# A change to a kernel

A Trainium2 kernel in raw Bass. Each change is traced through the code before it is run; then its result is given, and at the end why.

## The inputs

From the reference program:

~~~python
D_MODEL = 1024
BATCH = 1
SEQ = 1024
DEPTH = 1
DEC_BATCH = 8
DEC_SEQ = 16
PAST_LEN = 1024
CHUNK = 64
WINDOW = 128
HEAD_DIM = 64
N_HEADS_A = D_MODEL // (2 * HEAD_DIM)
N_KV_A = 2
GQA_GROUP = N_HEADS_A // N_KV_A
N_HEADS_B = D_MODEL // (2 * HEAD_DIM)
DK_B = 64
DV_B = 64
Q_A = N_HEADS_A * HEAD_DIM
KV_A = N_KV_A * HEAD_DIM
W_B = N_HEADS_B * DK_B
V_B = N_HEADS_B * DV_B
IN_WIDTH = Q_A + 2 * KV_A + 2 * W_B + 2 * V_B
SPLITS = (Q_A, Q_A + KV_A, Q_A + 2 * KV_A, Q_A + 2 * KV_A + W_B,
          Q_A + 2 * KV_A + 2 * W_B, Q_A + 2 * KV_A + 2 * W_B + V_B)
MIX_WIDTH = Q_A + V_B
N_EXPERTS = 16
N_GROUPS = 4
EXPERTS_PER_GROUP = N_EXPERTS // N_GROUPS
TOP_K = 2
D_EXPERT = D_MODEL // 2
RMS_EPS = 1e-6
NEG_INF = -1e30
kernel_name = 'hymba_swa_sink_hgrn2_grouped_moe_stream_step'
_drawn_inputs = setup_inputs
def setup_inputs(seed: int = 0) -> dict:
    key = jax.random.key(seed)
    ks = jax.random.split(key, 24)
    f32 = jnp.float32
    R = min(WINDOW, PAST_LEN)
    def nrm(k, shape, scale):
        return jax.random.normal(k, shape, f32) * scale
    return {
        'x_prompt': nrm(ks[0], (BATCH, SEQ, D_MODEL), 1.0),
        'x_sample': nrm(ks[1], (DEC_BATCH, DEC_SEQ, D_MODEL), 1.0),
        'cache_k': nrm(ks[2], (DEPTH, DEC_BATCH, R, N_KV_A, HEAD_DIM), 1.0),
        'cache_v': nrm(ks[3], (DEPTH, DEC_BATCH, R, N_KV_A, HEAD_DIM), 1.0),
        'state_hgrn': nrm(ks[4], (DEPTH, DEC_BATCH, N_HEADS_B, DK_B, DV_B), 0.5),
        'c_prompt': nrm(ks[5], (BATCH, D_MODEL), 1.0),
        'c_sample': nrm(ks[6], (DEC_BATCH, D_MODEL), 1.0),
        'w_ada': nrm(ks[7], (DEPTH, D_MODEL, 6 * D_MODEL), 0.5 * D_MODEL ** -0.5),
        'b_ada': nrm(ks[8], (DEPTH, 6 * D_MODEL), 0.02),
        'ln1': 1.0 + nrm(ks[9], (DEPTH, D_MODEL), 0.02),
        'ln2': 1.0 + nrm(ks[10], (DEPTH, D_MODEL), 0.02),
        'w_in': nrm(ks[11], (DEPTH, D_MODEL, IN_WIDTH), D_MODEL ** -0.5),
        'q_norm': 1.0 + nrm(ks[12], (DEPTH, HEAD_DIM), 0.02),
        'k_norm': 1.0 + nrm(ks[13], (DEPTH, HEAD_DIM), 0.02),
        'sinks': nrm(ks[14], (DEPTH, N_HEADS_A), 1.0),
        'lb_param': nrm(ks[15], (DEPTH, N_HEADS_B * DK_B), 0.5),
        'o_norm': 1.0 + nrm(ks[16], (DEPTH, DV_B), 0.02),
        'w_out': nrm(ks[17], (DEPTH, MIX_WIDTH, D_MODEL), MIX_WIDTH ** -0.5),
        'w_router': nrm(ks[18], (D_MODEL, N_EXPERTS), D_MODEL ** -0.5),
        'router_bias': nrm(ks[19], (N_EXPERTS,), 0.01),
        'w_e_gate': nrm(ks[20], (DEPTH, N_EXPERTS, D_MODEL, D_EXPERT), D_MODEL ** -0.5),
        'w_e_up': nrm(ks[21], (DEPTH, N_EXPERTS, D_MODEL, D_EXPERT), D_MODEL ** -0.5),
        'w_e_down': nrm(ks[22], (DEPTH, N_EXPERTS, D_EXPERT, D_MODEL), D_EXPERT ** -0.5),
    }
def setup_inputs(seed=0):
    import zlib
    import numpy as np
    out = dict(_drawn_inputs(seed))
    spreads = {}
    factors = {'ln1': 2.814,
     'q_norm': 22.847,
     'k_norm': 2.798,
     'sinks': 25.248,
     'o_norm': 5.174,
     'cache_v': 4.403,
     'ln2': 6.901,
     'router_bias': 3.51}
    for name, (base, spread) in spreads.items():
        noise = np.random.default_rng([zlib.crc32(name.encode()), seed]).standard_normal(out[name].shape)
        drawn = base * np.exp(spread * noise) if base else spread * noise
        out[name] = __import__('jax').numpy.asarray(drawn.astype(out[name].dtype))
    for name, factor in factors.items():
        out[name] = (out[name] * factor).astype(out[name].dtype)
    return out
~~~

## The kernel

This version passes the check below. Parts that the changes do not touch are left out, as marked.

~~~python
from contextlib import ExitStack
import concourse.bass as bass
from concourse import mybir
F32 = mybir.dt.float32
F32R = mybir.dt.float32r
I32 = mybir.dt.int32
ALU = mybir.AluOpType
ACT = mybir.ActivationFunctionType
AX_X = mybir.AxisListType.X
P = 128
D = 1024
KC = D // P
TP = 8
NT = TP + 1
NB = 8
L = 16
HD = 64
NKV = 2
G = 4
QW = 512
# ... lines 21 to 24 left out
NE = 16
# ... lines 26 to 37 left out
def bc(ap, axis, n):
    ap = ap.unsqueeze(axis)
    shape = list(ap.shape)
    shape[axis] = n
    return ap.to_broadcast(shape)
def last_bc(ap, n):
    return ap.to_broadcast(list(ap.shape)[:-1] + [n])
# ... lines 45 to 62 left out
CUM, EK, KB, QB = range(4)
# ... lines 64 to 74 left out
def stream_layer(nc, x, cond, cache_k, cache_v, state_in, w_ada, b_ada, ln1, ln2, w_in, q_norm, k_norm,
                 sinks, o_norm, w_out, w_router, router_bias, w_gate, w_up, w_down,
                 y, k_prompt, v_prompt, s_prompt, k_sample, v_sample, s_sample):
    d = dict(
# ... lines 79 to 81 left out
        h2=nc.dram_tensor("h2_d", (TABLE, D), F32).ap())
    top = ExitStack()
    with top:
        def sb(ctx, name, shape, dt=F32):
            return ctx.enter_context(nc.sbuf_tensor(name, shape, dt))
# ... lines 87 to 89 left out
            psum=top.enter_context(nc.psum_tensor("psum", [P, 8, 512], F32)), ident=sb(top, "ident", [P, P]),
# ... lines 91 to 111 left out
def load_expert(sp, b, d, e, par, after_gu=None, after_dn=None):
# ... lines 113 to 121 left out
def projection(nc, b, d, x, cond, w_ada, b_ada, ln1, ln2, w_in, q_norm, k_norm, o_norm, k_prompt, v_prompt, k_sample, v_sample):
    psum, ident, level_mask, s_const = b["psum"], b["ident"], b["level_mask"], b["s_const"]
    feat_d, tok_d, mod_rows_d, out_gate_d = d["feat"], d["tok"], d["mod_rows"], d["out_gate"]
    X0, J0, ADA, TURN = 0, 2, 6, 7
    with ExitStack() as ctx:
        def sb(name, shape, dt=F32):
            return ctx.enter_context(nc.sbuf_tensor("p_" + name, shape, dt))
# ... lines 129 to 149 left out
        eps, ss, rs = sb("eps", [P, 1]), sb("ss", [P, 1]), sb("rs", [P, 1])
# ... lines 151 to 373 left out
        def _(act):
# ... lines 375 to 379 left out
            def norm(t):
                act.wait_ge(x_loaded[t % 2], 16 * (t // 2 + 1))
                if t:
                    act.wait_ge(s["x_normed"], t)
                a(z[:, :, :].rearrange("p a n -> p (a n)"), x_in[:, t % 2, :], ACT.Square, accum_out=ss[:, :]).then_inc(s["x_squared"], 1)
                act.wait_ge(s["x_squared"], t + 1)
                link = Chain(act, s["x_rs"], 2 * t)
                link(a(rs[:, :], ss[:, :], ACT.Ln, scale=1.0 / D, bias=eps[:, :]))
                link(a(rs[:, :], rs[:, :], ACT.Exp, scale=-0.5))
                a(x_in[:, t % 2, :], x_in[:, t % 2, :], ACT.Copy, scale=rs[:, 0:1]).then_inc(s["x_normed"], 1)
# ... lines 390 to 570 left out
OUT_A, OUT_B, M0, M1, M2, M3, PJ0, PJ1 = range(8)
def sampling(nc, b, d, sinks, cache_k, cache_v, state_in, s_sample):
    psum, ident, mix_s = b["psum"], b["ident"], b["mix_p"][:, 1, :, :]
    KS = WIN + L
    BP = NB // 2
    FIRST_LEVEL = LEVELS.index(L // 2)
    NL = len(LEVELS) - FIRST_LEVEL
    with ExitStack() as ctx:
        def sb(name, shape, dt=F32):
            return ctx.enter_context(nc.sbuf_tensor("s_" + name, shape, dt))
# ... lines 581 to 587 left out
        state = sb("state", [P, 4, NB, HD])
# ... lines 589 to 602 left out
        score = sb("score", [P, NKV, BP, KS])
        top_s, neg_top, sink_e = (sb(n, [P, NKV, BP]) for n in ("top_s", "neg_top", "sink_e"))
        den, rec = sb("den", [P, NKV, BP]), sb("rec", [P, NKV, BP])
        pc_t = sb("pc_t", [P, 8, P])
        pn_t = sb("pn_t", [L, 8, P])
        o_a = sb("o_a", [P, BP, NKV, HD])
        exp_b, k_d, kd_tok, o_n = (sb(n, [P, QW]) for n in "exp_b k_d kd_tok o_n".split())
# ... lines 610 to 612 left out
        pair = sb("pair", [P, 2, 4, P])
# ... lines 614 to 619 left out
        o_sq = sb("o_sq", [P, 8, HD])
        o_ss, o_rs = sb("o_ss", [P, 8]), sb("o_rs", [P, 8])
# ... lines 622 to 630 left out
        def f4(ap):
            return ap.rearrange("p (c t) -> p c t", t=P)
# ... lines 633 to 692 left out
        def _(pe):
# ... lines 694 to 719 left out
            def level(i):
                pe.wait_ge(s["lv_ready"], i + 1)
                if i == 0:
                    pe.wait_ge(s["pair_clear"], 1)
                else:
                    pe.wait_ge(s["pair_ready"], i)
                for h in range(8):
                    r = slice((h % 2) * HD, (h % 2 + 1) * HD)
                    c = h // 2
                    last = pe.matmul(psum[:, PJ0 + h % 2, c * HD:(c + 1) * HD], k_l[r, i, c * P:(c + 1) * P],
                                     q_l[r, i, c * HD:(c + 1) * HD], start=True, stop=True)
                    if h >= 6:
                        last.then_inc(s["lv_mm"], 1)
# ... lines 733 to 774 left out
            for n in range(NB):
                for h in range(8):
# ... lines 777 to 780 left out
                    if n == NB - 1 and h >= 6:
                        last.then_inc(s["ob_mm"], 1)
            for bp in range(BP):
                last = pe.transpose(psum[:, OUT_A, bp * P:(bp + 1) * P], o_a[:, bp, :, :].rearrange("p k d -> p (k d)"), ident[:, :])
            last.then_inc(s["oa_turned"], 1)
# ... lines 786 to 790 left out
        def _(act):
            a = nc.scalar.activation
            def split(ks):
                act.wait_ge(s["w_out_loaded"], 3 * 16)
                for k in ks:
                    a(w_oh[:, k, :], w_raw[:, k, :], ACT.Copy).then_inc(s["wh_ready"], 1)
# ... lines 797 to 802 left out
            a(cache_t[:, :, :], psum[:, M0:M0 + 2, :].rearrange("p a (n t) -> p (a n) t", t=P), ACT.Copy).then_inc(s["cache_t_ready"], 1)
            act.wait_ge(s["qk_turned"], 1)
            a(q_t[:, :, :].rearrange("p n (g l) -> p g n l", g=G), psum[:, M2, :].rearrange("p (g n l) -> p g n l", g=G, l=L), ACT.Copy)
            a(k_new_t[:, :], psum[:, M3, 0:P], ACT.Copy).then_inc(s["qt_ready"], 1)
            for i in range(NL):
                act.wait_ge(s["gap_ready"], i + 1)
                a(gap[:, i, :], gap[:, i, :], ACT.Exp).then_inc(s["gap_exp"], 1)
            a(exp_b[:, :], cum, ACT.Exp).then_inc(s["expb_ready"], 1)
            act.wait_ge(s["kgap_ready"], 1)
            a(k_d[:, :], k_d[:, :], ACT.Exp).then_inc(s["kexp_ready"], 1)
            split(range(0, 2))
            act.wait_ge(s["top_ready"], 2)
            for n in range(8):
                kv, bp = n // BP, n % BP
                a(score[:, kv, bp, :], score[:, kv, bp, :], ACT.Exp, bias=neg_top[:, kv, bp:bp + 1],
                  accum_out=den[:, kv, bp:bp + 1])
            a(sink_e[:, :, :], sink_e[:, :, :], ACT.Exp).then_inc(s["probs_ready"], 1)
            act.wait_ge(s["pc_turned"], 1)
            a(pc_t[:, :, :], psum[:, M0:M0 + 2, :].rearrange("p a (n t) -> p (a n) t", t=P), ACT.Copy).then_inc(s["pt_ready"], 1)
            a(pn_t[:, :, :], psum[0:L, M2:M2 + 2, :].rearrange("p a (n t) -> p (a n) t", t=P), ACT.Copy).then_inc(s["pt_ready"], 1)
            split(range(2, 5))
            act.wait_ge(s["kd_turned"], 1)
            a(kd_tok[:, :], psum[:, OUT_B, :], ACT.Copy).then_inc(s["kdt_ready"], 1)
            split(range(5, KC))
            act.wait_ge(s["ob_mm"], 2)
            a(o_sq[:, :, :].rearrange("p (a c) d -> p a (c d)", a=2), psum[:, PJ0:PJ0 + 2, 0:4 * HD], ACT.Square).then_inc(s["osq_ready"], 1)
            act.wait_ge(s["oss_ready"], 1)
            inverse_root(o_ss[:, :], o_rs[:, :], HD, Chain(act, s["o_rs"]))
            act.wait_ge(s["oa_turned"], 1)
# ... lines 832 to 837 left out
        def _(dve):
# ... lines 839 to 858 left out
            dve.wait_ge(s["feat_loaded"], 16)
# ... lines 860 to 866 left out
            dve.tensor_tensor(by_request(k_d[:, :]), last_bc(by_request(cum)[:, :, L - 1:L], L),
                              by_request(e_k), ALU.add).then_inc(s["kgap_ready"], 1)
            dve.wait_ge(s["score_mm"], 2)
# ... lines 870 to 878 left out
            dve.tensor_scalar(neg_top[:, :, :], top_s[:, :, :], -1.0, None, ALU.mult).then_inc(s["top_ready"], 1)
            dve.tensor_tensor(sink_e[:, :, :], bc(sink[:, :], 2, BP), top_s[:, :, :], ALU.subtract).then_inc(s["top_ready"], 1)
            split(range(0, 2))
            dve.wait_ge(s["diag_mm"], 2)
            dve.tensor_tensor(pair[:, :, :, :].rearrange("p a h t -> p (a h) t"),
                              psum[:, PJ0:PJ0 + 2, :].rearrange("p a (h t) -> p (a h) t", t=P),
                              bc(ident[:, :], 1, 8), ALU.mult).then_inc(s["pair_clear"], 1)
            for i in range(NL):
                h = LEVELS[FIRST_LEVEL + i]
                dve.wait_ge(s["gap_exp"], i + 1)
# ... lines 889 to 891 left out
            dve.wait_ge(s["pair_clear"], 1)
# ... lines 893 to 901 left out
            dve.wait_ge(s["probs_ready"], 1)
# ... lines 903 to 905 left out
            dve.wait_ge(s["pv_mm"], 1)
            dve.tensor_tensor(o_a[:, :, :, :], psum[:, OUT_A, :].rearrange("p (k n d) -> p n k d", k=NKV, d=HD),
                              bc(rec[:, :, :].rearrange("p k n -> p n k"), 3, HD), ALU.mult).then_inc(s["oa_ready"], 1)
            split(range(4, KC))
            dve.wait_ge(s["state_mm"], 1)
# ... lines 911 to 914 left out
            dve.tensor_tensor(new, new, psum[:, M0:M0 + 4, :].rearrange("p c (n v) -> p (c n) v", v=HD), ALU.add).then_inc(s["state_ready"], 1)
            dve.wait_ge(s["osq_ready"], 1)
            dve.tensor_reduce(o_ss[:, :], o_sq[:, :, :], AX_X, ALU.add).then_inc(s["oss_ready"], 1)
# ... lines 918 to 924 left out
def mixing(nc, b, d, x, sinks, s_prompt):
    psum, ident, logit = b["psum"], b["ident"], b["logit"]
    OA, OB, M0, M1, S0, S1, W0, W1 = range(8)
    NL = len(LEVELS)
    GAPS = 3
    NU = NT
    with ExitStack() as ctx:
        def sb(name, shape, dt=F32):
            return ctx.enter_context(nc.sbuf_tensor("m_" + name, shape, dt))
# ... lines 934 to 939 left out
        feat, tok = sb("feat", [P, 2, 4, QW]), sb("tok", [P, 2, TOK])
        x_in, x2 = sb("x_in", [P, 2, D]), sb("x2", [P, 2, D])
        xw, h2, h2_t = sb("xw", [P, D]), sb("h2", [P, D]), sb("h2_t", [P, KC, P])
        lhs_h, lhs_l = sb("lhs_h", [P, KC, P], F32R), sb("lhs_l", [P, KC, P], F32R)
        ss, rs, eps = sb("ss", [P, 1]), sb("rs", [P, 1]), sb("eps", [P, 1])
        q_t, k_t = sb("q_t", [P, G, P]), sb("k_t", [P, 2 * P])
        v_sb = sb("v_sb", [P, 2, KW])
        dist = sb("dist", [P, 2, 2 * P])
        sink = sb("sink", [P, NKV * G])
        score = sb("score", [P, G, 2 * P])
        p_t = sb("p_t", [P, 2 * G, P])
        top_s, neg_top, sink_e = (sb(n, [P, G]) for n in ("top_s", "neg_top", "sink_e"))
        den, rec = sb("den", [P, NKV, G]), sb("rec", [P, NKV, G])
        o_a = sb("o_a", [P, G, NKV, HD])
        exp_b, q_e, k_d, kd_tok = (sb(n, [P, QW]) for n in ("exp_b", "q_e", "k_d", "kd_tok"))
# ... lines 955 to 967 stand in the diff
        s = {n: sem(n) for n in names}
        feat_loaded, tok_loaded, x_loaded, x2_stored = ([sem(f"{n}{i}") for i in range(2)]
                                                        for n in ("feat_loaded", "tok_loaded", "x_loaded", "x2_stored"))
        ctx.callback(retire, nc, sems)
        block = ctx.enter_context(nc.Block())
        def f4(ap):
            return ap.rearrange("p (c t) -> p c t", t=P)
        def alone(eng):
            eng.sem_inc(s["waits_alone"], 1)
        def tile_of(u):
            return TP if u == 0 else u - 1
        def rows(t):
            return slice(t * P, (t + 1) * P)
        def mixed(u, half):
            part = slice(4 * half, 4 * half + 4)
            return mix_p[:, (u + 1) % 2, part, :]
        def fts(t, i):
            return feat[:, t % 2, i, :]
        def toks(t, a, n):
            return tok[:, t % 2, a:a + n]
        def table_row(i, u):
            return table[:, i, tile_of(u) // TP, :]
        @block.sync
        def _(sp):
            def load_tile(t):
                if t >= 2:
                    sp.wait_ge(s["lv_mm"], 2 * NL * (t - 1))
                    sp.wait_ge(s["qe_ready"], t - 1)
                    sp.wait_ge(s["kexp_ready"], t - 1)
                sp.dma_start(feat[:, t % 2, :, :].rearrange("p a (c r) -> p (a c) r", r=P),
                             d["feat"][:, :, :, rows(t)].rearrange("p a c r -> p (a c) r")).then_inc(feat_loaded[t % 2], 16)
# ... lines 999 to 1006 left out
            def store(u):
                sp.wait_ge(s["x2_ready"], u + 1)
                sp.dma_start(d["y"][rows(tile_of(u)), :], x2[:, u % 2, :]).then_inc(x2_stored[u % 2], 16)
# ... lines 1010 to 1030 left out
            sp.wait_ge(s["state_ready"], TP + 1)
            for h in range(2):
                sp.dma_start(s_prompt.rearrange("(c h) k v -> h k c v", h=2)[h], state[h * HD:(h + 1) * HD, :, :]).then_inc(s["stored"], 16)
            store_h2(NU - 2)
            store(NU - 1)
            store_h2(NU - 1)
            sp.wait_ge(s["stored"], 2 * 16)
            sp.wait_ge(s["h2_stored"], 16 * NU)
            sp.wait_ge(x2_stored[0], 16 * ((NU + 1) // 2))
            sp.wait_ge(x2_stored[1], 16 * (NU // 2))
        @block.gpsimd
        def _(pool):
            pool.iota(dist[:, 0, :], pattern=[[-1, 2 * P]], base=P, channel_multiplier=1,
                      allow_small_or_imprecise_dtypes=True).then_inc(s["dist_made"], 1)
            def make_gap(t, i):
                n = t * NL + i
                h = LEVELS[i]
                if n >= GAPS:
                    pool.wait_ge(s["lv_mm"], 2 * (n - GAPS + 1))
                c, e = (f.rearrange("p (n two h) -> p n two h", two=2, h=h) for f in (fts(t, CUM), fts(t, EK)))
                g = gap[:, n % GAPS, :].rearrange("p (n two h) -> p n two h", two=2, h=h)
                mid = last_bc(c[:, :, 0, h - 1:h], h)
                pool.tensor_tensor(g[:, :, 0, :], e[:, :, 0, :], mid, ALU.add)
                pool.tensor_tensor(g[:, :, 1, :], c[:, :, 1, :], mid, ALU.subtract).then_inc(s["gap_ready"], 1)
            def weigh(u):
                pool.wait_ge(s["x2_ready"], u + 1)
                if u >= 1:
# ... lines 1058 to 1073 stand in the diff
                    alone(pool)
                    pool.tensor_copy(v_sb[:, 0, :], v_sb[:, 1, :]).then_inc(s["v_moved"], 1)
                    pool.wait_ge(s["v_moved"], t)
# ... lines 1077 to 1082 stand in the diff
                    alone(pool)
                pool.tensor_tensor(q_e[:, :], fts(t, QB), exp_b[:, :], ALU.mult).then_inc(s["qe_ready"], 1)
                for i in range(3, NL):
                    make_gap(t, i)
            weigh(NU - 2)
            weigh(NU - 1)
        @block.tensor
        def _(pe):
            def turn4(dst, src, done):
                for c in range(4):
                    last = pe.transpose(psum[:, dst, c * P:(c + 1) * P], src[:, c * P:(c + 1) * P], ident[:, :])
                last.then_inc(done, 1)
            def fill(u, k):
                if k % 4 == 0:
                    pe.wait_ge(s["lhs_ready"], 2 * u + k // 4 + 1)
                if k == 0 and u:
                    pe.wait_ge(s["x1_ready"], u)
                for n in range(2):
                    cols = slice(n * 512, (n + 1) * 512)
                    wh, wl = w_h[:, k, cols], w_l[:, k, cols]
                    out = psum[:, W0 + n, :]
# ... lines 1104 to 1113 left out
            def logits(u):
# ... lines 1115 to 1117 left out
                last.then_inc(s["logit_mm"], 1)
# ... lines 1119 to 1121 left out
            def scores(t, kv):
                pe.wait_ge(s["qt_ready"], t + 1)
                if kv:
                    pe.wait_ge(s["pt_ready"], t * 2 + 1)
                for g in range(G):
                    last = pe.matmul(psum[:, S0 + g // 2, (g % 2) * 256:(g % 2) * 256 + 256],
                                     q_t[kv * HD:(kv + 1) * HD, g, :], k_t[kv * HD:(kv + 1) * HD, :], start=True, stop=True)
                last.then_inc(s["score_mm"], 1)
            def turn_probs(t, kv):
                pe.wait_ge(s["probs_ready"], t * 2 + kv + 1)
                for n in range(8):
                    last = pe.transpose(psum[:, S0 + n // 4, (n % 4) * P:(n % 4 + 1) * P],
                                        score[:, n // 2, (n % 2) * P:(n % 2 + 1) * P], ident[:, :])
                last.then_inc(s["probs_turned"], 1)
            def values(t, kv):
                pe.wait_ge(s["pt_ready"], t * 2 + kv + 1)
# ... lines 1138 to 1140 left out
                for g in range(G):
                    col = (g * NKV + kv) * HD
                    for half in range(2):
                        last = pe.matmul(psum[:, OA, col:col + HD], p_t[:, 2 * g + half, :],
                                         v_sb[:, half, kv * HD:(kv + 1) * HD], start=(half == 0), stop=(half == 1))
                last.then_inc(s["pv_mm"], 1)
            def level(t, i):
                n = t * NL + i
                pe.wait_ge(s["lv_ready"], n + 1)
                if i == 0:
                    pe.wait_ge(s["pair_clear"], t + 1)
                else:
                    pe.wait_ge(s["pair_ready"], n)
                for h in range(8):
                    r = slice((h % 2) * HD, (h % 2 + 1) * HD)
                    c = h // 2
                    last = pe.matmul(psum[:, M0 + h % 2, c * HD:(c + 1) * HD], gap[r, n % GAPS, c * P:(c + 1) * P],
# ... lines 1158 to 1202 stand in the diff
                level(t, 6)
# ... lines 1204 to 1209 stand in the diff
                for h in range(8):
                    c = h // 2
                    last = pe.matmul(psum[(h % 2) * HD:(h % 2 + 1) * HD, M1, c * HD:(c + 1) * HD],
                                     kd_tok[:, h * HD:(h + 1) * HD], i_b[:, h * HD:(h + 1) * HD], start=True, stop=True)
# ... lines 1214 to 1219 stand in the diff
                              start=(h < 2), stop=False, skip_group_check=True)
                for h in range(8):
                    r = slice((h % 2) * HD, (h % 2 + 1) * HD)
                    c = slice((h // 2) * HD, (h // 2 + 1) * HD)
                    last = pe.matmul(psum[:, OA + h % 2, c], q_e[r, (h // 2) * P:(h // 2 + 1) * P], state[r, h // 2, :],
# ... lines 1225 to 1231 stand in the diff
            turn_ob(TP - 1)
            pe.wait_ge(s["mixb_ready"], TP)
            turn_h2(u - 1)
            for k in range(4, KC):
                fill(u, k)
            logits(u - 1)
            pe.wait_ge(s["logit_ready"], u)
            turn_h2(u)
            logits(u)
        @block.scalar
        def _(act):
            a = nc.scalar.activation
            nc.scalar.preload_act_table_set(LN_EXP)
            def probs(t, kv):
                act.wait_ge(s["top_ready"], t * 2 + kv + 1)
                for g in range(G):
                    a(score[:, g, :], score[:, g, :], ACT.Exp, bias=neg_top[:, g:g + 1], accum_out=den[:, kv, g:g + 1])
                act.wait_ge(s["sinkgap_ready"], t * 2 + kv + 1)
                a(sink_e[:, :], sink_e[:, :], ACT.Exp).then_inc(s["probs_ready"], 1)
            def copy_probs(t, kv):
                act.wait_ge(s["probs_turned"], t * 2 + kv + 1)
                a(p_t[:, :, :], psum[:, S0:S0 + 2, :].rearrange("p a (n t) -> p (a n) t", t=P), ACT.Copy).then_inc(s["pt_ready"], 1)
            def gap_exp(t, i):
                n = t * NL + i
                act.wait_ge(s["gap_ready"], n + 1)
                a(gap[:, n % GAPS, :], gap[:, n % GAPS, :], ACT.Exp).then_inc(s["gap_exp"], 1)
            def high(u, half):
                if u:
                    act.wait_ge(s["lhs_used"], 2 * (u - 1) + half + 1)
                    act.wait_ge(s["mixb_ready" if half else "mixa_ready"], u)
                    alone(act)
                a(lhs_h[:, 4 * half:4 * half + 4, :], mixed(u, half), ACT.Copy).then_inc(s["lhs_h_ready"], 1)
            def keep_ob(t):
                act.wait_ge(s["ob_turned"], t + 1)
                a(mixed(t + 1, 1), f4(psum[:, OB, :]), ACT.Copy).then_inc(s["mixb_ready"], 1)
            def keep_h2(u):
                act.wait_ge(s["h2_turned"], u + 1)
# ... lines 1269 to 1323 stand in the diff
            keep_h2(u - 1)
            norm(u)
            keep_h2(u)
        @block.vector
        def _(dve):
            link = Chain(dve, s["dve_chain"])
            dve.memset(k_t[:, :], 0.0)
            dve.memset(v_sb[:, :, :], 0.0)
            dve.memset(eps[:, :], EPS).then_inc(s["eps_made"], 1)
            dve.wait_ge(s["dist_made"], 1)
            link(dve.scalar_tensor_tensor(out=dist[:, 1, :], in0=dist[:, 0, :], scalar=-1.0, in1=dist[:, 0, :],
                                          op0=ALU.mult, op1=ALU.max))
            dve.memset(dist[0:HD, 1, P + HD:2 * P], FAR)
            link(dve.memset(dist[HD:P, 1, 0:HD], FAR))
            link(dve.tensor_copy(dist[:, 0, :], dist[:, 1, :]))
            link(dve.memset(dist[:, 0, 0:P], FAR))
            dve.memset(state[:, :, :], 0.0).then_inc(s["state_ready"], 1)
            dve.wait_ge(s["state_ready"], 1)
            def rest(u, half):
                dve.wait_ge(s["lhs_h_ready"], 2 * u + half + 1)
                part = slice(4 * half, 4 * half + 4)
                dve.tensor_tensor(lhs_l[:, part, :], mixed(u, half), lhs_h[:, part, :].bitcast(F32), ALU.subtract).then_inc(s["lhs_ready"], 1)
            def decayed(t, i):
                n, h = t * NL + i, LEVELS[i]
                dve.wait_ge(s["gap_exp"], n + 1)
                if n >= 2:
                    dve.wait_ge(s["lv_mm"], 2 * (n - 1))
                second = lambda ap: ap.rearrange("p (n two h) -> p n two h", two=2, h=h)[:, :, 1, :]
                dve.tensor_tensor(q_l[:, i % 2, :].rearrange("p (n h) -> p n h", h=h), second(fts(t, QB)),
                                  second(gap[:, n % GAPS, :]), ALU.mult).then_inc(s["lv_ready"], 1)
            def place(t, i):
                h = LEVELS[i]
                dve.wait_ge(s["lv_mm"], 2 * (t * NL + i + 1))
                alone(dve)
                for a in range(2):
                    out = pair[:, a, :, :].rearrange("p e (n two h) -> p e n two h", two=2, h=h)[:, :, :, 1, :]
                    m = bc(b["level_mask"][:, i, :].rearrange("p (n h) -> p n h", h=h).bitcast(I32), 1, 4)
                    src = psum[:, M0 + a, 0:4 * HD].rearrange("p (e n h) -> p e n h", e=4, h=h)
                    last = dve.copy_predicated(out, m, src)
                last.then_inc(s["pair_ready"], 1)
            def tops(t, kv):
                dve.wait_ge(s["score_mm"], t * 2 + kv + 1)
                for g in range(G):
                    ins = dve.scalar_tensor_tensor(out=score[:, g, :], in0=dist[:, min(t, 1), :], scalar=-slope(kv * G + g),
                                                   in1=psum[:, S0 + g // 2, (g % 2) * 256:(g % 2) * 256 + 256],
                                                   op0=ALU.mult, op1=ALU.add)
                link(ins)
                link(dve.tensor_reduce(top_s[:, :], score[:, :, :], AX_X, ALU.max))
                link(dve.tensor_tensor(top_s[:, :], top_s[:, :], sink[:, kv * G:(kv + 1) * G], ALU.max))
                dve.tensor_scalar(neg_top[:, :], top_s[:, :], -1.0, None, ALU.mult).then_inc(s["top_ready"], 1)
                dve.tensor_tensor(sink_e[:, :], sink[:, kv * G:(kv + 1) * G], top_s[:, :], ALU.subtract).then_inc(s["sinkgap_ready"], 1)
            def denominators(t, kv):
                dve.wait_ge(s["probs_ready"], t * 2 + kv + 1)
                link(dve.tensor_tensor(den[:, kv, :], den[:, kv, :], sink_e[:, :], ALU.add))
                link(dve.reciprocal(rec[:, kv, :], den[:, kv, :]))
            def residual(u):
# ... lines 1380 to 1383 left out
                if u >= 2:
                    dve.wait_ge(x2_stored[u % 2], 16 * (u // 2))
                    dve.wait_ge(s["xw_ready"], u - 1)
                    alone(dve)
                dve.tensor_tensor(x2t.rearrange("p (a n) -> p a n", a=2), psum[:, W0:W0 + 2, :],
                                  table_row(0, u).rearrange("p (a n) -> p a n", a=2), ALU.mult).then_inc(s["x1_ready"], 1)
                dve.wait_ge(s["x1_ready"], u + 1)
                dve.wait_ge(x_loaded[u % 2], 16 * (u // 2 + 1))
                dve.tensor_tensor(x2t, x2t, x_in[:, u % 2, :], ALU.add).then_inc(s["x2_ready"], 1)
            def normed(u):
                dve.wait_ge(s["rs_ready"], 2 * u + 2)
                dve.wait_ge(s["xw_ready"], u + 1)
                if u:
                    dve.wait_ge(s["h2_stored"], 16 * u)
                    dve.wait_ge(s["h2_turned"], u)
                    alone(dve)
                dve.scalar_tensor_tensor(out=h2[:, :], in0=xw[:, :], scalar=rs[:, 0:1], in1=table_row(1, u),
                                         op0=ALU.mult, op1=ALU.add).then_inc(s["h2_ready"], 1)
            def keep_logits(u):
                dve.wait_ge(s["logit_mm"], u + 1)
                dve.tensor_copy(logit[:, tile_of(u), :], psum[:, OA, 0:NE]).then_inc(s["logit_ready"], 1)
# ... lines 1405 to 1452 stand in the diff
                    alone(dve)
                for a in range(2):
                    ins = dve.tensor_tensor(o_n[:, :].rearrange("p (c a d) -> p a c d", a=2, d=HD)[:, a],
                                            psum[:, OA + a, 0:4 * HD].rearrange("p (c d) -> p c d", d=HD),
# ... lines 1457 to 1463 stand in the diff
            keep_logits(u - 1)
            residual(u)
            normed(u)
            keep_logits(u)
def route(nc, b, d, router_bias):
    psum, ident = b["psum"], b["ident"]
    with ExitStack() as ctx:
        def sb(name, shape, dt=F32):
            return ctx.enter_context(nc.sbuf_tensor("q_" + name, shape, dt))
# ... lines 1473 to 1485 left out
        tile_sum, before = sb("tile_sum", [P, NT, NE]), sb("before", [P, NT, NE])
# ... lines 1487 to 1489 left out
        place = sb("place", [P, NT, NE])
# ... lines 1491 to 1517 left out
        def _(pool):
# ... lines 1519 to 1530 left out
            pool.affine_select(out=lower[:, :, :], in_=ones[:, 0:16].rearrange("p (e j) -> p e j", e=4), compare_op=ALU.is_gt,
                               fill=0.0, base=0, pattern=[[1, 4], [-1, 4]], channel_multiplier=0).then_inc(s["pool_made"], 1)
        @block.scalar
        def _(act):
            act.wait_ge(s["nlogit_ready"], 1)
            nc.scalar.activation(tmp[:, :, :], tmp[:, :, :], ACT.Exp, scale=-1.0).then_inc(s["e_ready"], 1)
# ... lines 1537 to 1549 left out
        def _(dve):
# ... lines 1551 to 1610 left out
            dve.tensor_tensor(entry[:, :, 1, :], in_list[:, :, :], bc(flat(w_k[:, :, :]), 2, SLOTS), ALU.mult).then_inc(s["entries_ready"], 1)
# ... lines 1612 to 1631 left out
def experts(nc, b, d):
    psum, ident = b["psum"], b["ident"]
    KD = DE // P
    FIRST_PART = 5
    with ExitStack() as ctx:
        def sb(name, shape, dt=F32):
            return ctx.enter_context(nc.sbuf_tensor("e_" + name, shape, dt))
# ... lines 1639 to 1693 left out
        def _(pool):
# ... lines 1695 to 1698 left out
            def alone():
                pool.sem_inc(s["waits_alone"], 1)
# ... lines 1701 to 1904 left out
_OUTS = [(TABLE, D), (P, KW), (P, KW), (8, HD, HD), (P, KW), (P, KW), (NB, 8, HD, HD)]
def kernel(**inputs):
# ... lines 1907 to 1926 left out
    y, kp, vp, sp, ks, vs, ss = (r[f"out_{i}"] for i in range(len(_OUTS)))
# ... lines 1928 to 1930 left out
~~~

## The check

Each version is built for the chip and then run in the instruction-level simulator with its race detector on. The run must end, and the outputs must be finite and agree with the reference within bounds. A version can fail by a data race, a semaphore race, a deadlock, NaN or inf, wrong values, a read of memory that it has not written, or a refusal by the build. The simulator fills memory that was never written with NaN and refuses most reads of bytes that still belong to an earlier tile.

## Change 1, to the kernel above

~~~diff
--- before.py
+++ after.py
@@ -955,13 +955,14 @@
         o_n = sb("o_n", [P, QW])
         o_sq = kd_tok[:, :].rearrange("p (h d) -> p h d", d=HD)
         gap = sb("gap", [P, GAPS, QW])
+        prod, head_cols = sb("prod", [P, QW]), sb("head_cols", [P, 2])
         q_l = sb("q_l", [P, 2, QW // 2])
         pair = sb("pair", [P, 2, 4, P])
         state = sb("state", [P, 4, HD])
         o_ss, o_rs = sb("o_ss", [P, 8]), sb("o_rs", [P, 8])
         names = """sinks_loaded table_loaded act_chain dve_chain dist_made eps_made state_ready qk_turned qt_ready
             kgap_ready kexp_ready expb_ready qe_ready v_moved v_ready gap_ready gap_exp lv_ready diag_mm pair_clear lv_mm pair_ready
-            score_mm top_ready sinkgap_ready probs_ready probs_turned pt_ready pv_mm oa_ready kd_turned kdt_ready state_mm
+            prod_ready score_mm top_ready sinkgap_ready probs_ready probs_turned pt_ready pv_mm oa_ready kd_turned kdt_ready state_mm
             ob_mm osq_ready oss_ready o_rs ob_ready oa_turned mixa_ready ob_turned mixb_ready stored waits_alone
             lhs_h_ready lhs_ready lhs_used x1_ready x2_ready squared rs_ready xw_ready h2_ready h2_stored h2_turned h2t_ready
             logit_mm logit_ready""".split()
@@ -1058,16 +1059,16 @@
                     pool.wait_ge(s["h2_ready"], u)
                 alone(pool)
                 pool.tensor_tensor(xw[:, :], x2[:, u % 2, :], table_row(2, u), ALU.mult).then_inc(s["xw_ready"], 1)
+            pool.memset(head_cols[:, :], 0.0)
+            pool.memset(head_cols[0:HD, 0:1], 1.0)
+            pool.memset(head_cols[HD:P, 1:2], 1.0)
             for t in range(TP):
                 pool.wait_ge(feat_loaded[t % 2], 16 * (t // 2 + 1))
                 make_gap(t, 0)
                 make_gap(t, 1)
                 if t >= 1:
-                    pool.wait_ge(s["kd_turned"], t)
-                pool.tensor_tensor(f4(k_d[:, :]), f4(fts(t, EK)), last_bc(f4(fts(t, CUM))[:, :, P - 1:P], P), ALU.add).then_inc(s["kgap_ready"], 1)
-                if t >= 1:
-                    weigh(t - 1)
-                make_gap(t, 2)
+                    pool.wait_ge(s["diag_mm"], t)
+                pool.tensor_tensor(prod[:, :], fts(t, KB), fts(t, QB), ALU.mult).then_inc(s["prod_ready"], 1)
                 pool.wait_ge(tok_loaded[t % 2], 16 * (t // 2 + 1))
                 if t >= 1:
                     pool.wait_ge(s["pv_mm"], 2 * t)
@@ -1077,6 +1078,12 @@
                 else:
                     pool.wait_ge(s["eps_made"], 1)
                 pool.tensor_copy(v_sb[:, 1, :], toks(t, TOK_V, KW)).then_inc(s["v_ready"], 1)
+                if t >= 1:
+                    pool.wait_ge(s["kd_turned"], t)
+                pool.tensor_tensor(f4(k_d[:, :]), f4(fts(t, EK)), last_bc(f4(fts(t, CUM))[:, :, P - 1:P], P), ALU.add).then_inc(s["kgap_ready"], 1)
+                make_gap(t, 2)
+                if t >= 1:
+                    weigh(t - 1)
                 pool.wait_ge(s["expb_ready"], t + 1)
                 if t >= 1:
                     pool.wait_ge(s["ob_mm"], 2 * t)
@@ -1158,45 +1165,45 @@
                                      q_l[r, i % 2, c * HD:(c + 1) * HD], start=True, stop=True)
                     if h >= 6:
                         last.then_inc(s["lv_mm"], 1)
-            for t in range(TP):
+            def turn_qk(t):
                 pe.wait_ge(tok_loaded[t % 2], 16 * (t // 2 + 1))
                 if t:
-                    pe.wait_ge(s["mixa_ready"], t)
+                    pe.wait_ge(s["pt_ready"], 2 * t)
                 qk = toks(t, TOK_Q, QW + KW)
                 for c in range(5):
                     last = pe.transpose(psum[:, S0 + c // 4, (c % 4) * P:(c % 4 + 1) * P], qk[:, c * P:(c + 1) * P], ident[:, :])
                 last.then_inc(s["qk_turned"], 1)
-                pe.wait_ge(feat_loaded[t % 2], 16 * (t // 2 + 1))
-                pe.wait_ge(s["state_ready"], t + 1)
-                for h in range(8):
-                    r = slice((h % 2) * HD, (h % 2 + 1) * HD)
-                    c = slice((h // 2) * P, (h // 2 + 1) * P)
-                    last = pe.matmul(psum[:, M0 + h % 2, c], fts(t, KB)[r, c], fts(t, QB)[r, c], start=True, stop=True)
-                    if h >= 6:
-                        last.then_inc(s["diag_mm"], 1)
+            def diagonal(t):
+                pe.wait_ge(s["prod_ready"], t + 1)
+                for c in range(4):
+                    last = pe.matmul(psum[:, M0, 2 * c:2 * c + 2], prod[:, c * P:(c + 1) * P], head_cols[:, :], start=True, stop=True)
+                last.then_inc(s["diag_mm"], 1)
+            turn_qk(0)
+            diagonal(0)
+            for t in range(TP):
+                scores(t, 0)
                 fill(t, 0)
-                scores(t, 0)
                 level(t, 0)
+                fill(t, 1)
+                fill(t, 2)
+                level(t, 1)
+                turn_probs(t, 0)
+                fill(t, 3)
                 if t:
                     turn_ob(t - 1)
-                fill(t, 1)
-                level(t, 1)
+                level(t, 2)
                 if t:
                     pe.wait_ge(s["mixb_ready"], t)
                     turn_h2(t - 1)
-                fill(t, 2)
-                level(t, 2)
-                turn_probs(t, 0)
+                scores(t, 1)
+                level(t, 3)
                 if t:
                     logits(t - 1)
-                fill(t, 3)
+                fill(t, 4)
                 values(t, 0)
-                scores(t, 1)
-                level(t, 3)
-                fill(t, 4)
                 level(t, 4)
+                turn_probs(t, 1)
                 fill(t, 5)
-                turn_probs(t, 1)
                 level(t, 5)
                 fill(t, 6)
                 values(t, 1)
@@ -1204,6 +1211,8 @@
                 pe.wait_ge(s["kexp_ready"], t + 1)
                 turn4(OB, k_d, s["kd_turned"])
                 fill(t, 7)
+                if t + 1 < TP:
+                    turn_qk(t + 1)
                 pe.wait_ge(s["kdt_ready"], t + 1)
                 pe.wait_ge(s["pair_ready"], (t + 1) * NL)
                 i_b = toks(t, TOK_I, QW)
@@ -1214,6 +1223,7 @@
                 last.then_inc(s["state_mm"], 1)
                 pe.wait_ge(s["oa_ready"], t + 1)
                 pe.wait_ge(s["qe_ready"], t + 1)
+                pe.wait_ge(s["state_ready"], t + 1)
                 for h in range(8):
                     c = slice((h // 2) * HD, (h // 2 + 1) * HD)
                     pe.matmul(psum[:, OA + h % 2, c], pair[:, h % 2, h // 2, :], i_b[:, h * HD:(h + 1) * HD],
@@ -1225,7 +1235,10 @@
                                      start=False, stop=True, skip_group_check=True)
                     if h >= 6:
                         last.then_inc(s["ob_mm"], 1)
-                turn4(S0, o_a[:, :, :, :].rearrange("p g k d -> p (g k d)"), s["oa_turned"])
+                if t + 1 < TP:
+                    diagonal(t + 1)
+                pe.wait_ge(s["x1_ready"], t + 1)
+                turn4(W0, o_a[:, :, :, :].rearrange("p g k d -> p (g k d)"), s["oa_turned"])
             u = NU - 1
             for k in range(4):
                 fill(u, k)
@@ -1269,55 +1282,70 @@
                 a(h2_t[:, :, :], psum[:, OA:OA + 2, :].rearrange("p a (k r) -> p (a k) r", r=P), ACT.Copy).then_inc(s["h2t_ready"], 1)
             def norm(u):
                 act.wait_ge(s["x2_ready"], u + 1)
-                a(score[:, :, :].rearrange("p g n -> p (g n)"), x2[:, u % 2, :], ACT.Square, accum_out=ss[:, :]).then_inc(s["squared"], 1)
+                if u < NU - 2:
+                    if u:
+                        act.wait_ge(s["logit_mm"], u)
+                        alone(act)
+                    out = h2_t[:, :, :].rearrange("p k r -> p (k r)")
+                else:
+                    out = score[:, :, :].rearrange("p g n -> p (g n)")
+                a(out, x2[:, u % 2, :], ACT.Square, accum_out=ss[:, :]).then_inc(s["squared"], 1)
                 act.wait_ge(s["squared"], u + 1)
                 link = Chain(act, s["rs_ready"], 2 * u)
                 link(a(rs[:, :], ss[:, :], ACT.Ln, scale=1.0 / D, bias=eps[:, :]))
                 link(a(rs[:, :], rs[:, :], ACT.Exp, scale=-0.5))
-            act.wait_ge(s["eps_made"], 1)
-            high(0, 0)
-            high(0, 1)
-            for t in range(TP):
+            def keep_qk(t):
                 act.wait_ge(s["qk_turned"], t + 1)
                 link = Chain(act, s["act_chain"], t)
                 a(q_t[:, :, :], f4(psum[:, S0, :]), ACT.Copy)
                 link(a(k_t[:, 0:P], k_t[:, P:2 * P], ACT.Copy))
                 a(k_t[:, P:2 * P], psum[:, S1, 0:P], ACT.Copy).then_inc(s["qt_ready"], 1)
-                gap_exp(t, 0)
+            act.wait_ge(s["eps_made"], 1)
+            high(0, 0)
+            high(0, 1)
+            gap_exp(0, 0)
+            gap_exp(0, 1)
+            keep_qk(0)
+            for t in range(TP):
                 if t:
                     act.wait_ge(s["qe_ready"], t)
                     act.wait_ge(s["state_ready"], t + 1)
                     alone(act)
                 a(exp_b[:, :], fts(t, CUM), ACT.Exp).then_inc(s["expb_ready"], 1)
-                gap_exp(t, 1)
+                if t:
+                    norm(t - 1)
+                gap_exp(t, 2)
+                act.wait_ge(s["kgap_ready"], t + 1)
+                a(k_d[:, :], k_d[:, :], ACT.Exp).then_inc(s["kexp_ready"], 1)
+                gap_exp(t, 3)
+                probs(t, 0)
+                copy_probs(t, 0)
+                gap_exp(t, 4)
                 if t:
                     keep_ob(t - 1)
                     high(t, 1)
-                act.wait_ge(s["kgap_ready"], t + 1)
-                a(k_d[:, :], k_d[:, :], ACT.Exp).then_inc(s["kexp_ready"], 1)
-                gap_exp(t, 2)
-                probs(t, 0)
-                if t:
                     keep_h2(t - 1)
-                gap_exp(t, 3)
-                copy_probs(t, 0)
-                gap_exp(t, 4)
                 gap_exp(t, 5)
                 probs(t, 1)
                 gap_exp(t, 6)
                 copy_probs(t, 1)
+                if t + 1 < TP:
+                    gap_exp(t + 1, 0)
+                    gap_exp(t + 1, 1)
                 act.wait_ge(s["kd_turned"], t + 1)
                 a(kd_tok[:, :], psum[:, OB, :], ACT.Copy).then_inc(s["kdt_ready"], 1)
+                if t + 1 < TP:
+                    keep_qk(t + 1)
                 act.wait_ge(s["ob_mm"], t * 2 + 2)
                 a(o_sq.rearrange("p (a c) d -> p a (c d)", a=2), psum[:, OA:OA + 2, 0:4 * HD], ACT.Square).then_inc(s["osq_ready"], 1)
+                act.wait_ge(s["oa_turned"], t + 1)
+                a(mixed(t + 1, 0), f4(psum[:, W0, :]), ACT.Copy).then_inc(s["mixa_ready"], 1)
+                high(t + 1, 0)
                 act.wait_ge(s["oss_ready"], t + 1)
                 olink = Chain(act, s["o_rs"], 2 * t)
                 olink(a(o_rs[:, :], o_ss[:, :], ACT.Ln, scale=1.0 / HD, bias=eps[:, :]))
                 olink(a(o_rs[:, :], o_rs[:, :], ACT.Exp, scale=-0.5))
-                act.wait_ge(s["oa_turned"], t + 1)
-                a(mixed(t + 1, 0), f4(psum[:, S0, :]), ACT.Copy).then_inc(s["mixa_ready"], 1)
-                high(t + 1, 0)
-                norm(t)
+            norm(TP - 1)
             u = NU - 1
             keep_ob(TP - 1)
             high(u, 1)
@@ -1405,48 +1433,7 @@
             rest(0, 0)
             rest(0, 1)
             dve.wait_ge(s["sinks_loaded"], 16)
-            for t in range(TP):
-                decayed(t, 0)
-                dve.wait_ge(s["diag_mm"], t * 2 + 2)
-                if t:
-                    dve.wait_ge(s["ob_mm"], 2 * t)
-                    alone(dve)
-                dve.tensor_tensor(pair[:, :, :, :].rearrange("p a h t -> p (a h) t"), psum[:, M0:M0 + 2, :].rearrange("p a (h t) -> p (a h) t", t=P),
-                                  bc(ident[:, :], 1, 8), ALU.mult).then_inc(s["pair_clear"], 1)
-                decayed(t, 1)
-                if t:
-                    normed(t - 1)
-                tops(t, 0)
-                if t:
-                    rest(t, 1)
-                dve.wait_ge(s["pair_clear"], t + 1)
-                place(t, 0)
-                decayed(t, 2)
-                place(t, 1)
-                denominators(t, 0)
-                decayed(t, 3)
-                place(t, 2)
-                if t:
-                    keep_logits(t - 1)
-                decayed(t, 4)
-                place(t, 3)
-                tops(t, 1)
-                decayed(t, 5)
-                place(t, 4)
-                decayed(t, 6)
-                denominators(t, 1)
-                place(t, 5)
-                dve.wait_ge(s["pv_mm"], t * 2 + 2)
-                dve.tensor_tensor(o_a[:, :, :, :], psum[:, OA, :].rearrange("p (g k d) -> p g k d", g=G, d=HD),
-                                  bc(rec[:, :, :].rearrange("p k g -> p g k"), 3, HD), ALU.mult).then_inc(s["oa_ready"], 1)
-                place(t, 6)
-                residual(t)
-                dve.wait_ge(s["osq_ready"], t + 1)
-                dve.tensor_reduce(o_ss[:, :], o_sq[:, :, :], AX_X, ALU.add).then_inc(s["oss_ready"], 1)
-                link(dve.tensor_tensor(state[:, :, :], state[:, :, :],
-                                       last_bc(f4(exp_b[:, :])[:, :, P - 1:P], HD), ALU.mult))
-                dve.tensor_tensor(state[:, :, :], state[:, :, :], psum[:, M1, 0:4 * HD].rearrange("p (c v) -> p c v", v=HD),
-                                  ALU.add).then_inc(s["state_ready"], 1)
+            def heads_normed(t):
                 dve.wait_ge(s["o_rs"], t * 2 + 2)
                 if t:
                     dve.wait_ge(s["ob_turned"], t)
@@ -1457,7 +1444,53 @@
                                             bc(o_rs[:, 4 * a:4 * a + 4], 2, HD), ALU.mult)
                 link(ins)
                 dve.tensor_tensor(o_n[:, :], o_n[:, :], toks(t, TOK_G, QW), ALU.mult).then_inc(s["ob_ready"], 1)
+            for t in range(TP):
+                decayed(t, 0)
+                dve.wait_ge(s["diag_mm"], t + 1)
+                if t:
+                    dve.wait_ge(s["ob_mm"], 2 * t)
+                    alone(dve)
+                dve.tensor_tensor(pair[:, :, :, :], last_bc(psum[:, M0, 0:8].rearrange("p (c a) -> p a c", a=2).unsqueeze(3), P),
+                                  bc(bc(ident[:, :], 1, 4), 1, 2), ALU.mult).then_inc(s["pair_clear"], 1)
+                decayed(t, 1)
+                tops(t, 0)
+                dve.wait_ge(s["pair_clear"], t + 1)
+                place(t, 0)
+                if t:
+                    heads_normed(t - 1)
+                decayed(t, 2)
+                place(t, 1)
+                if t:
+                    normed(t - 1)
+                denominators(t, 0)
+                decayed(t, 3)
+                place(t, 2)
+                if t:
+                    rest(t, 1)
+                decayed(t, 4)
+                tops(t, 1)
+                place(t, 3)
+                if t:
+                    keep_logits(t - 1)
+                decayed(t, 5)
+                place(t, 4)
+                denominators(t, 1)
+                decayed(t, 6)
+                place(t, 5)
+                dve.wait_ge(s["pv_mm"], t * 2 + 2)
+                dve.tensor_tensor(o_a[:, :, :, :], psum[:, OA, :].rearrange("p (g k d) -> p g k d", g=G, d=HD),
+                                  bc(rec[:, :, :].rearrange("p k g -> p g k"), 3, HD), ALU.mult).then_inc(s["oa_ready"], 1)
+                place(t, 6)
+                residual(t)
+                dve.wait_ge(s["ob_mm"], 2 * t + 2)
+                link(dve.tensor_tensor(state[:, :, :], state[:, :, :],
+                                       last_bc(f4(exp_b[:, :])[:, :, P - 1:P], HD), ALU.mult))
+                dve.tensor_tensor(state[:, :, :], state[:, :, :], psum[:, M1, 0:4 * HD].rearrange("p (c v) -> p c v", v=HD),
+                                  ALU.add).then_inc(s["state_ready"], 1)
+                dve.wait_ge(s["osq_ready"], t + 1)
+                dve.tensor_reduce(o_ss[:, :], o_sq[:, :, :], AX_X, ALU.add).then_inc(s["oss_ready"], 1)
                 rest(t + 1, 0)
+            heads_normed(TP - 1)
             u = NU - 1
             normed(u - 1)
             rest(u, 1)
~~~

### Trace

1. Hunks in order.
 - Allocation: new `prod` [P,512], `head_cols` [P,2] and semaphore `prod_ready`.
 - Pool: three memsets of `head_cols`; a product into `prod`; `k_d`, `make_gap(t, 2)` and `weigh` move.
 - PE: `turn_qk(t)` gates on `pt_ready`; `diagonal(t)` writes M0 columns 0..7; the order changes; the `o_a` transpose goes to W0.
 - ACT: `keep_qk` split out, gap exponentials issued a tile ahead, `norm` squares into `h2_t`, `keep_ob` and `norm` move.
 - DVE: `heads_normed` goes one tile later; `pair` comes from 8 PSUM columns; the state update waits on `ob_mm`.

2. Values of the diagonal. `matmul(psum[:, M0, 2*c:2*c+2], prod[:, c*P:(c+1)*P], head_cols)` contracts 128 feature rows. Column 0 sums rows 0..63 and column 1 rows 64..127, so column 2c+a is head 2c+a. DVE reads `"p (c a) -> p a c"`, matching the old h = 2c+a placement. Both inputs have shape [P,2,4,128], one from PSUM and one from SBUF, which is legal. Each output has `start=True, stop=True` and nothing accumulates. The arithmetic agrees with the old diagonal.

3. Can `diagonal(t+1)` overwrite M0 too early? PE has passed `pair_ready >= (t+1)*NL`, so `place(t, 6)` has read M0. Counts: `diag_mm` rises once per tile; DVE waits t+1 and Pool waits t before rewriting `prod`. For t=0, 3, 7 these are 1/0, 4/3 and 8/7, consistent. M1 still holds the state product, and `level(t+1, 0)` waits on `pair_clear`, issued after DVE's state update. Closed.

4. Does S0/S1 survive the early `turn_qk(t+1)`? It waits `pt_ready >= 2(t+1)`, so `copy_probs(t, 1)` has finished reading. `keep_qk(t+1)` overwrites `q_t` and `k_t` only after `qk_turned`, later on PE than `scores(t, 1)`. The Trainium skill states that matmuls complete in program order, which closes this.

5. W0 for `o_a`: `pe.wait_ge(s["x1_ready"], t + 1)` follows the residual's read of W0 and W1. `fill(t+1, 0)` waits `lhs_ready` 2(t+1)+1, from `rest(t+1, 0)`, itself after `high(t+1, 0)` and the ACT copy out of W0. Ordered.

6. Is there a cycle in a middle tile, t=3?
 - DVE: `tops(3,0)` needs the first scores; `place(3,0)` needs level 0; `heads_normed(2)` needs `o_rs` 6, produced at the end of ACT's tile 2.
 - ACT: `norm(2)` needs `x2_ready` 3 and `logit_mm` 2, both earlier. `gap_exp(3,3)` needs Pool's gap 3, gated on level 0, q_e and `weigh(2)`, all reachable.
 - PE: `turn_probs(3,0)` follows `probs(3,0)`; `turn_ob(2)` follows `heads_normed(2)`. Level 2 precedes the `mixb_ready` wait, while ACT reaches `keep_ob(2)` after `gap_exp(3,4)`, which needs only level 1.
 - `scores(3,1)` needs `h2_ready` 3 through `turn_h2`; `normed(2)` follows `place(3,1)`. `keep_logits(2)` needs `place(3,3)`, available before PE's `values(3,0)`.
 - Tail: `gap_exp(4,0)` and `(4,1)` need levels 4 and 5 of tile 3, both ahead of `kd_turned`. `diagonal(4)` needs the product after those gaps.
 First trip: `gap_exp(0,0)`, `(0,1)` and `turn_qk(0)` stand before the loop. Last: t=7 skips the lookahead and `heads_normed(7)` follows the loop, before `turn_ob(7)` needs it. No printed cycle; SP's loop is left out.

7. Buffers with changed lifetime. `state` is rewritten after `ob_mm` 2t+2, so PE has read it; the next read, in tile t+1, waits `state_ready` t+2. `norm(u)` writes `h2_t` only after `logit_mm >= u`, and `keep_h2(u)` follows through `rs_ready`, h2 and `h2_turned`. For u=7 and 8 it uses `score`, last read by `turn_probs(7,1)`, which precedes `ob_mm`. `x2` is reused after `normed(u-2)` waited on `rs_ready`. `feat` reads by `prod` precede the levels that `load_tile` waits for. The waits for `tok` reload are in left-out lines.

8. Do the three writes of `head_cols` stand in an order? `pool.memset(head_cols[:, :], 0.0)` covers 128x2. `pool.memset(head_cols[0:HD, 0:1], 1.0)` and `pool.memset(head_cols[HD:P, 1:2], 1.0)` rewrite bytes of it. No `then_inc` hangs on the first and no wait stands between. PE's read is gated by `prod_ready`, attached to a later Pool instruction, but that does not separate the memsets from each other.

9. Could queue order close it? The Trainium skill says the GpSimd queue is FIFO per core, and that consecutive Pool instructions form no barrier between cores; a cross-core dependency needs a semaphore wait. Here each partition keeps its own core, so that page's specific hazard does not apply to the bytes. Yet FIFO gives issue and start order; it does not state that the earlier write has landed before an overlapping one is issued.

10. How does the surrounding code treat the same relation? `link(dve.tensor_copy(dist[:, 0, :], ...))` before `memset(dist[:, 0, 0:P])` orders a pure overwrite on one engine. `v_moved`, incremented and waited on by Pool itself, orders Pool's read of `v_sb[:, 1, :]` before its overwrite. `link` on the first `k_t` copy does likewise on ACT. The new memsets have no counterpart, so two overlapping pairs of writes on one engine have nothing between them.

11. The new tensors hold 2056 bytes per partition, and the total cannot be formed from the printed lines.

12. Forecast: the new counts and banks trace cleanly. The one open place is the unordered rewrite of `head_cols`, met at the start of Pool's block on every schedule. A race report between these memsets is the likeliest first failure. A pass remains possible if in-order execution on the same partitions counts as an order.

Verdict before the run: it fails with a data race (chance of passing: 35 in 100).

### Result

The version failed with a data race.

~~~text
RaceCondition: Single-core race (core 0)
WRITE(m_head_cols) without proper synchronization with prior op WRITE(m_head_cols) which is Pool instruction #83, but this WRITE is only synchronized with Pool instructions through #81.
Prior Instruction I-4017 :  PL Memset out=[dt.float32@m_head_cols_set:[[2, 128], [1, 2]]] mode=Const constant=0 
Current Instruction I-4018 :  PL Memset out=[dt.float32@m_head_cols_set:[[2, 64], [1, 1]]] mode=Const constant=1065353216 
~~~

## Trying a fix

Step 8 found it: the message's prior write I-4017, Pool instruction #83, is the whole `head_cols` zero fill; I-4018 writes 1.0 (1065353216) into `[0:HD, 0:1]`, synchronized only through #81. The `[HD:P, 1:2]` write has the same slip. Four disjoint quarters remove both overlaps without a semaphore.

~~~diff
--- before.py
+++ after.py
@@ -1060,5 +1060,6 @@
                 alone(pool)
                 pool.tensor_tensor(xw[:, :], x2[:, u % 2, :], table_row(2, u), ALU.mult).then_inc(s["xw_ready"], 1)
-            pool.memset(head_cols[:, :], 0.0)
+            pool.memset(head_cols[0:HD, 1:2], 0.0)
+            pool.memset(head_cols[HD:P, 0:1], 0.0)
             pool.memset(head_cols[0:HD, 0:1], 1.0)
             pool.memset(head_cols[HD:P, 1:2], 1.0)
~~~

The four memsets write each element of `head_cols` once, with unchanged values, so neither pair of writes needs an order. PE still waits for `prod_ready`, which a later Pool instruction raises, as `eps_made` covers the earlier memsets on DVE. No count and no space total changes. The remaining risk is a fault that this early stop hid, above all around the later `heads_normed` read of `tok`, whose reload waits are left out. Chance of passing: 77 in 100.

The patched version failed with a data race.

~~~text
RaceCondition: Serialization hazard (Pool instruction with Q7 core 4 writing SBUF partitions 64-79 then Pool instruction with Q7 core 0 writing SBUF partitions 64-79): the earlier instruction is Pool instruction #82 and engine Pool is only synchronized with Pool instructions through #81 when the current instruction issues; two Q7 cores both reading, or both writing, the same 16 SBUF partitions at the same time can corrupt data and hang the Pool engine (seen on trn2 hardware). Make the Pool engine wait for the earlier instruction's completion before it issues the current one.
Earlier instruction:
I-4016 :  PL Iota out=[dt.float32@m_dist_set:[[512, 128], [1, 256]]] pattern=[[-1, 256]] base=128 channel_multiplier=1  update:S[m_dist_made]++1
Current instruction:
I-4018 :  PL Memset out=[dt.float32@m_head_cols_set+128:[[2, 64], [1, 1]]] mode=Const constant=0 
~~~

### A second try, on top of the first

The overlap of writes is gone; a second fault, which it hid and the first patch kept, now shows. I-4016, the `iota` into `dist`, is Pool instruction #82 and starts at partition 0, so Q7 core 4 writes partitions 64-79. I-4018, `pool.memset(head_cols[HD:P, 0:1], 0.0)`, starts at 64, so core 0 writes them, while Pool is synchronized only through #81. Change 1 already had such a start in its `[HD:P, 1:2]` memset, and `make_gap(0, 0)` goes back to starts at 0. Pool would need waits on both sides. Moving the four disjoint writes to DVE instead avoids every change of core. They must then reach PE: placed ahead of the `eps` memset, they are covered by `eps_made`, which PE has to await before `diagonal(0)`.

~~~diff
--- before.py
+++ after.py
@@ -1060,8 +1060,4 @@
                 alone(pool)
                 pool.tensor_tensor(xw[:, :], x2[:, u % 2, :], table_row(2, u), ALU.mult).then_inc(s["xw_ready"], 1)
-            pool.memset(head_cols[0:HD, 1:2], 0.0)
-            pool.memset(head_cols[HD:P, 0:1], 0.0)
-            pool.memset(head_cols[0:HD, 0:1], 1.0)
-            pool.memset(head_cols[HD:P, 1:2], 1.0)
             for t in range(TP):
                 pool.wait_ge(feat_loaded[t % 2], 16 * (t // 2 + 1))
@@ -1181,4 +1177,5 @@
                 last.then_inc(s["diag_mm"], 1)
             turn_qk(0)
+            pe.wait_ge(s["eps_made"], 1)
             diagonal(0)
             for t in range(TP):
@@ -1358,4 +1355,8 @@
             link = Chain(dve, s["dve_chain"])
             dve.memset(k_t[:, :], 0.0)
+            dve.memset(head_cols[0:HD, 1:2], 0.0)
+            dve.memset(head_cols[HD:P, 0:1], 0.0)
+            dve.memset(head_cols[0:HD, 0:1], 1.0)
+            dve.memset(head_cols[HD:P, 1:2], 1.0)
             dve.memset(v_sb[:, :, :], 0.0)
             dve.memset(eps[:, :], EPS).then_inc(s["eps_made"], 1)
~~~

Every printed Pool instruction of `mixing` now starts at partition 0, so its cores keep their partitions. DVE raises `eps_made` before its first printed wait and raises it once, so PE's wait for 1 adds no cycle and no count race. The values stay the same. Both faults struck before the first tile, so the changed order of the tiles is still untested; the left-out `tok` reload wait is the main risk. Chance of passing: 77 in 100.

The patched version passed the check.

The run confirms that the four writes on DVE and PE's wait for `eps_made` pass the check; the patched version was not run on a chip. The patch cures both faults and keeps the change's purpose. It gives up only the place of the `head_cols` setup on Pool, and ties PE's first `diagonal` to DVE's first memsets. No run tested PE's wait alone. The `tok` reload, feared in both forecasts, brought no report. No other printed place needs mending.

## Why change 1 failed

Two rules decide the case. The first is the checker's: overlapping writes on one Pool queue need a wait or an explicit drain between them, since queue order does not count as completion.

The Trainium skill's GPSIMD page says consecutive Pool instructions are no barrier between cores.

In change 1 the second write, `pool.memset(head_cols[0:HD, 0:1], 1.0)`, broke only the first rule; its pair with the zero fill is the one that the first run reported. The third write, `pool.memset(head_cols[HD:P, 1:2], 1.0)`, broke both rules: it rewrote bytes of the zero fill, which starts at partition 0, from other cores. On a chip a late zero could replace the 1 and spoil the diagonal (not run).

Before the change the printed lines of `mixing` broke neither rule: `head_cols` did not exist, the buffers that Pool rewrites each tile had waits before the rewrite, and the printed Pool operands all began at partition 0.

The trace in hindsight. The forecast was right, and by the right cause. Step 8 decided it, and step 10 compared the writes with the ordered overwrites nearby.

Step 9 is false in "Here each partition keeps its own core, so that page's specific hazard does not apply to the bytes". Cores are counted from the operand's start partition, so in the third memset partitions 64..127 belong to cores 0..3, against cores 4..7 in the first. The first try's run reported this kind of hazard between the `iota` and a memset that starts at 64.

The first result settles step 12's doubt whether in-order execution on the same partitions counts as an order for the checker: it does not. Step 12's "one open place" also held the hazard that step 9 dismissed. Step 6 rested partly on left-out lines, and step 7 left the `tok` reload to them; the patched version passed with both as they were.

To carry over. When a change adds Pool instructions, check each pair of overlapping writes for a semaphore wait or an explicit drain between them, and count the cores from each operand's start partition, against the Pool instructions before and after on other buffers too, before dismissing the cross-core hazard.
